# A change to a kernel

A Trainium2 kernel in raw Bass. Each change is traced through the code before it is run; then its result is given, and at the end why.

## The inputs

From the reference program:

~~~python
D_MODEL = 1024
BATCH = 1
SEQ = 512
DEPTH = 2
CHUNK = 64
HGRN_BLOCK = 16
SB_BLOCK = 128
N_EVEN = (DEPTH + 1) // 2
N_ODD = DEPTH // 2
A_HEADS = 4
A_DK = 128
A_DV = 128
A_QK = A_HEADS * A_DK
A_V = A_HEADS * A_DV
B_HEADS = 4
B_HD = 128
B_WIDTH = B_HEADS * B_HD
P_EVEN = 2 * A_QK + 2 * A_V + 3 * B_WIDTH
MIX_EVEN = A_V + B_WIDTH
C_HEADS = 8
C_DQK = 64
C_DV = 128
C_QK = C_HEADS * C_DQK
C_V = C_HEADS * C_DV
C_CONV = 4
P_ODD = 2 * C_QK + 2 * C_V + 2 * C_HEADS
FFN_DIM = 2816
FFN_CONV = 3
EPS = 1e-6
DEPTH_2 = 1
HEAD_DIM = 64
N_HEADS = D_MODEL // HEAD_DIM
N_HEADS_A = N_HEADS // 2
N_HEADS_B = N_HEADS - N_HEADS_A
DILATED_CONFIGS = ((128, 1), (512, 4), (2048, 16))
BLOCK = 128
KV_RANK = D_MODEL // 8
IDX_HEADS = 8
IDX_DIM = 64
IDX_SCALE = (IDX_HEADS * IDX_DIM) ** -0.5
TOPK_MAX = 256
D_FF = -(-8 * D_MODEL // (3 * 256)) * 256
D_IN = sum(SPLITS)
_drawn_inputs = setup_inputs
def setup_inputs(seed=0):
    out = dict(first_inputs(seed))
    for name, value in second_inputs(seed + 1).items():
        if name != "x":
            out[name + "_2"] = value
    return out
def setup_inputs(seed=0):
    import zlib
    import numpy as np
    out = dict(_drawn_inputs(seed))
    spreads = {}
    factors = {'norm_mix_g': 4.187,
     'norm_ffn_g': 4.337,
     'hgrn_norm_g': 7.382,
     'odd_conv_b': 7.48,
     'odd_norm_g': 8.0,
     'ffn_conv_b': 5.152,
     'b_ada_2': 3.361,
     'g_attn_2': 3.771,
     'kv_norm_g_2': 8.0,
     'g_ffn_2': 8.0,
     'g_final_2': 2.791}
    for name, (base, spread) in spreads.items():
        noise = np.random.default_rng([zlib.crc32(name.encode()), seed]).standard_normal(out[name].shape)
        drawn = base * np.exp(spread * noise) if base else spread * noise
        out[name] = jnp.asarray(drawn.astype(out[name].dtype))
    for name, factor in factors.items():
        out[name] = (out[name] * factor).astype(out[name].dtype)
    return out
~~~

## The kernel

This version passes the check below. Parts that the changes do not touch are left out, as marked.

~~~python
from contextlib import ExitStack
import numpy as np
import concourse.bass as bass
from concourse import mybir
F32 = mybir.dt.float32
F32R = mybir.dt.float32r
U8 = mybir.dt.uint8
ALU = mybir.AluOpType
ACT = mybir.ActivationFunctionType
ds = bass.ds
P = 128
D = 1024
T = 512
KT = D // P
NTB = T // P
# ... lines 16 to 21 left out
TRI = sum(T - P * i for i in range(NTB))
# ... lines 23 to 39 left out
N0, G0 = {}, {}
# ... lines 41 to 66 left out
CONST = [("ident", 128), ("ones", 128), ("neg_incl", 128), ("neg_ones", 128), ("after", 128),
# ... lines 68 to 74 left out
def constants():
# ... lines 76 to 78 left out
    c[:, CST["ident"]:][:, :128] = (p == f)
# ... lines 80 to 87 left out
    mult = (dist >= 0) * ((dist <= 128).astype(int) + (dist % 4 == 0) + (dist % 16 == 0))
# ... lines 89 to 114 left out
def build(nc, x_in, wstream, adastream, c_in, cols_in, const_in, mask_in, gatew_in, wuk_in, wuv_in, out):
    with ExitStack() as ctx:
# ... lines 117 to 132 left out
        sqt = sb("sq_tile", [P, 2, T])
        sqacc = sb("sq_acc", [P, T])
# ... lines 135 to 138 left out
        G = [ctx.enter_context(nc.psum_tensor(f"gemm{i}", [P, T], F32)) for i in range(4)]
# ... lines 140 to 142 left out
        def const(name, n=128, rows=P):
            return cst[0:rows, CST[name]:CST[name] + n]
        def col(name, i=0, n=1):
            return cols[:, ds(COL[name] + i, n)]
        with ExitStack() as r:
            Hhi = sb("h_hi", [P, KT, T], F32R, r)
            Hlo = sb("h_lo", [P, KT, T], F32R, r)
# ... lines 150 to 155 left out
        with ExitStack() as r:
# ... lines 157 to 165 left out
            E1 = [QKP[:, TRI * i:TRI * i + TRI] for i in range(3)]
            PP = [work[:].rearrange("p a t -> p (a t)")[:, 0:TRI], PT[:, 12:16, :].rearrange("p a t -> p (a t)")[:, 0:TRI]]
# ... lines 168 to 175 left out
            def stick_parts(h):
                return [(slice(512 * b, min(512 * b + 512, TRI)), SETS[h][b][:, 0:512 if b < 2 else 256]) for b in range(3)]
        with ExitStack() as r:
            sb("o_over_h", [P, 2 * KT * T], F32, r)
            NUM = ada_raw[:].rearrange("p s (a t) -> p (s a) t", t=T)
            OE = sb("o_e", [P, 2, TRI], F32, r)
            OW = sb("o_w", [P, 2, TRI], F32, r)
# ... lines 183 to 200 left out
                GMR = sb("o_gm_hilo", [PAIR, T], F32R, gates)
                GIR = sb("o_gi_hilo", [PAIR, T], F32R, gates)
        with ExitStack() as r:
            sb("b_over_h", [P, 2 * KT * T], F32, r)
            T2 = sb("b_t2", [P, 18, T], F32, r)
            VA = sb("b_va", [P, NTB, T], F32, r)
            SC = sb("b_score", [P, TRI], F32, r)
            DL = sb("b_dist", [P, 1024], F32, r)
            BI = sb("b_bias", [P, 4, TRI], F32, r)
            zmem = ada_raw[:].rearrange("p s n -> p (s n)")
            Z = [zmem[:, TRI * i:TRI * i + TRI] for i in range(3)] + [cact[:].rearrange("p m n -> p (m n)")[:, 0:TRI]]
# ... lines 212 to 217 stand in the diff
            wirow = PS[0:8, 0, 0:T]
            top8 = sb("b_top8", [P, 24], F32, r)
            mx = sb("b_mx", [P, 16], F32, r)
            nmx = sb("b_nmx", [P, 16], F32, r)
            rsm = sb("b_rsm", [P, 16], F32, r)
            sm = sb("b_sm", [P, 16], F32, r)
        const_in_sem = sem("const_loaded")
        x_loaded = [sem(f"x_loaded{m}") for m in range(4)]
        cols_loaded = sem("cols_loaded")
        mask_loaded = sem("mask_loaded")
        c_loaded = [sem(f"c_loaded{m}") for m in range(2)]
# ... lines 229 to 238 left out
        gfree = [sem(f"gemm_free{i}") for i in range(4)]
# ... lines 240 to 248 left out
        hhi_ready = sem("h_hi_tiles")
        h_ready = sem("h_tiles")
# ... lines 251 to 257 left out
        S = {}
        def sig(name):
            if name not in S:
                S[name] = sem(name)
            return S[name]
        block = ctx.enter_context(nc.Block())
        FILL = {"even_in": 0, "even_out": 1, "ffn0": 2, "odd_in": 3, "odd_out": 4, "ffn1": 5,
                "idx_in": 6, "attn_out": 7, "ffn2": 8}
# ... lines 266 to 268 left out
        def _(sp):
            for m in range(2):
                sp.dma_start(X[:, 2 * m:2 * m + 2, :], x_in[:, 2 * m:2 * m + 2, :]).then_inc(x_loaded[m], 16)
            def ada(a, slot):
                sp.wait_ge(ada_used, a - ADA_SLOTS + 1)
                sp.dma_start(ada_raw[:, slot, :], adastream[ds(a, 1)].rearrange("a p n -> p (a n)")).then_inc(ada_loaded[slot], 16)
            def weights(n, slot, wait):
                if wait:
                    sp.wait_ge(w_split, n - RAW + 1)
                sp.dma_start(raw[:, slot, :], wstream[ds(n, 1)].rearrange("a p n -> p (a n)")).then_inc(raw_loaded[slot], 16)
# ... lines 279 to 307 left out
            sp.wait_ge(h_ready, KT * 5)
# ... lines 309 to 320 left out
        def _(pool):
            def split_at(n, it, u, wait):
# ... lines 323 to 329 left out
                pool.tensor_tensor(wlo[s][:], raw[:, u % RAW, :], whi[s][:].bitcast(F32), ALU.subtract).then_inc(w_split, 1)
# ... lines 331 to 340 left out
        def _(pe):
# ... lines 342 to 345 left out
            def tile_chunk(n, s, bank, uses):
                pe.wait_ge(w_split, n + 1)
                pe.wait_ge(gfree[bank], uses)
                for k in range(KT):
                    mm = three(G[bank][:], whi[s][:, k * P:(k + 1) * P], wlo[s][:, k * P:(k + 1) * P],
                               Hhi[:, k, :], Hlo[:, k, :], k == 0, k == KT - 1)
                mm.then_inc(pe_done, 1)
            def token_body(n, s0, uses, between=None):
                for u in range(4):
# ... lines 355 to 358 left out
                    for j in range(NTB):
                        if u == 0:
                            pe.wait_ge(gfree[j], uses[j])
                        for kk in range(2):
                            k = 2 * u + kk
                            a, b = Hhi[:, k, j * P:(j + 1) * P], Hlo[:, k, j * P:(j + 1) * P]
# ... lines 365 to 369 left out
            def first_tiles(phase, fill, count=2, before={}):
                for u in range(count):
                    pe.wait_ge(gfree[u], G0[phase][u])
                for k in range(KT):
                    if k in before:
                        before[k]()
                    pe.wait_ge(h_ready, KT * fill + k + 1)
# ... lines 377 to 396 left out
            def down(phase, p_fill):
                with pe.Fori(0, 2) as i:
                    c = 0
                    for m in range(4):
                        k = 0
                        pe.wait_ge(gfree[m], i + G0[phase][m])
# ... lines 403 to 460 left out
            def stick_z(h):
                if h == 0:
                    for u in (2, 3):
                        pe.wait_ge(gfree[u], G0["even_out"][u])
# ... lines 465 to 469 left out
                for u in range(2):
                    pe.wait_ge(gfree[u], G0["even_in"][u] + (6 + h if h < 2 else 9))
# ... lines 472 to 476 left out
                if h == 2:
                    pe.wait_ge(sig("stick_evict"), 1)
                    pe.wait_ge(gfree[1], G0["even_in"][1] + 9)
# ... lines 480 to 606 left out
            pe.wait_ge(h_ready, KT * FILL["even_out"] + 7)
# ... lines 608 to 624 left out
            def output_gate(c):
# ... lines 626 to 629 left out
                for k in range(KT):
                    mm = three(M[3][:], whi[n % SPL][:, k * P:(k + 1) * P], wlo[n % SPL][:, k * P:(k + 1) * P],
                               Hhi[:, k, :], Hlo[:, k, :], k == 0, k == KT - 1)
# ... lines 633 to 637 left out
            def mscores(h):
                rows = slice(64 * (h % 2), 64 * (h % 2) + 64)
                if h == 0:
                    for u in range(4):
                        pe.wait_ge(gfree[u], G0["odd_out"][u])
# ... lines 643 to 645 left out
                for i in range(NTB):
                    b, o = BANK_I[i]
                    mm = pe.matmul(G[b][:, o:o + T - P * i], QK[rows, 4 + h // 2, i * P:(i + 1) * P], QK[rows, h // 2, i * P:T],
# ... lines 649 to 664 left out
            def msquares(h):
                pe.matmul(M[0][0:8, :], head_row(h), sqt[:, h % 2, :], start=False, stop=True, tile_position=(0, 0),
# ... lines 667 to 706 left out
            for u in (2, 3):
                tile_chunk(N0["odd_out"] + u, (N0["odd_out"] + u) % SPL, u, G0["odd_out"][u])
            for u in range(4):
                tile_chunk(4 + N0["odd_out"] + u, (N0["odd_out"] + u) % SPL, u, 1 + G0["odd_out"][u])
# ... lines 711 to 720 left out
            for c in range(2, 6):
                tile_chunk(N0["idx_in"] + c, (N0["idx_in"] + c) % SPL, c % 4, G0["idx_in"][c % 4] + c // 4)
            def index_logits(h):
                rows = slice(64 * (h % 2), 64 * (h % 2) + 64)
                bk = M if h % 2 else G
                if h == 0:
                    for u in range(4):
                        pe.wait_ge(gfree[u], G0["attn_in"][u])
# ... lines 729 to 733 left out
                for j in range(NTB):
                    b, o = BANK_J[j]
                    mm = pe.matmul(bk[b][:, o:o + P * (j + 1)], T2[rows, h // 2, j * P:(j + 1) * P], T2[rows, 4, 0:P * (j + 1)],
# ... lines 737 to 739 left out
            for j in range(NTB):
                mm = pe.transpose(M[3][:, 8 * j:8 * j + 8], wirow[:, j * P:(j + 1) * P], const("ident")[0:8, 0:8])
# ... lines 742 to 746 left out
            for j in range(NTB):
                mm = pe.matmul(normps[:, j:j + 1], sqt[:, 0, j * P:(j + 1) * P], const("ones")[:, 0:1], start=True, stop=True)
            mm.then_inc(norm_sum, 1)
            def attn_tiles(first):
                for u in range(4):
                    tile_chunk(N0["attn_in"] + first + u, (N0["attn_in"] + u) % SPL, u, G0["attn_in"][u] + first // 4)
# ... lines 753 to 762 left out
            token_body(N0["attn_in"] + 8, N0["attn_in"] + 8, [g + 2 for g in G0["attn_in"]])
            def scores(p):
                if p == 0:
                    pe.wait_ge(sig("vb_copied"), 4)
                    pe.wait_ge(gfree[3], G0["attn_out"][3])
                else:
                    if p == 4:
                        pe.wait_ge(gfree[1], G0["attn_out"][1])
                    pe.wait_ge(sig("att_z"), 2 * p)
                q0, k0 = (10, 14) if p < 4 else (6, 0)
                for a, j in SCORE_ORDER:
                    rows = slice(64 * a, 64 * a + 64)
                    b, o = PAIR_J[a][j]
                    if (a, j) == (1, 1):
                        pe.wait_ge(sig("att_half"), p + 1)
                    mm = pe.matmul(SB5[b][:, o:o + P * (j + 1)], T2[rows, q0 + p % 4, j * P:(j + 1) * P],
                                   T2[rows, k0 + p % 4, 0:P * (j + 1)], start=True, stop=True)
                    if (a, j) == (0, 1):
# ... lines 781 to 806 stand in the diff
                        h = 2 * (p % 4) + a
                        mm = pe.matmul(G[2][64 * a:64 * a + 64, i * P:T], v[:, i, 64 * h:64 * h + 64],
                                       PS[:, a, OFF_I[i]:OFF_I[i] + T - P * i], start=(i == 0), stop=(i == NTB - 1))
                        if i == NTB - 1:
                            mm.then_inc(sig(f"att_o{a}"), 1)
            scores(0)
            for u in range(2):
                tile_chunk(N0["attn_in"] + 12 + u, (N0["attn_in"] + u) % SPL, u, G0["attn_in"][u] + 3)
            scores(1)
            for u in range(2):
                tile_chunk(N0["attn_in"] + 14 + u, (N0["attn_in"] + 2 + u) % SPL, u, G0["attn_in"][u] + 4)
            for p in range(8):
                turn(p, (0, 1))
# ... lines 820 to 826 stand in the diff
            down("down2", 2)
            norm(6)
        @block.vector
        def _(dve):
            link = Link(dve, dve_step)
            diags = [0]
            inverses_done = [0]
            def product_sum(w, c, start, total):
                dve.tensor_tensor_reduce(w, w, c, 1.0, start, ALU.mult, ALU.add, total).then_inc(ada_used, 1)
            def ada_chunks(q, turn, us, c):
                if us[0] == 0:
# ... lines 838 to 845 left out
            def residual(n, m, bank, gate):
                dve.wait_ge(pe_done, n + 1)
                dve.scalar_tensor_tensor(out=X[:, ds(m, 1), :].rearrange("p a t -> p (a t)"), in0=G[bank][:], scalar=modv[:, ds(gate + m, 1)],
                                         in1=X[:, ds(m, 1), :].rearrange("p a t -> p (a t)"), op0=ALU.mult, op1=ALU.add).then_inc(gfree[bank], 1)
            def add_square(r, m, slot, first):
                dve.wait_ge(sq_ready, m + KT * r + 1)
                if first:
                    ins = dve.tensor_copy(sqacc[:], sqt[:, slot, :])
                else:
                    dve.wait_ge(sq_added, m + KT * r)
                    ins = dve.tensor_tensor(sqacc[:], sqacc[:], sqt[:, slot, :], ALU.add)
                ins.then_inc(sq_added, 1)
            def inverse_rms(n, src):
                dve.wait_ge(rms_ready, src)
                return dve.reciprocal(rst[:, 0:n], rms[:, 0:n])
# ... lines 861 to 867 left out
            def norm(r, fill, g, shift_scale, first_gain=None):
# ... lines 869 to 871 left out
                link(dve.scalar_tensor_tensor(out=a, in0=modv[:, shift_scale[1]:shift_scale[1] + 8], scalar=1.0, in1=g,
# ... lines 873 to 875 left out
                else:
# ... lines 877 to 879 left out
                    link(dve.tensor_tensor(a, a, first_gain, ALU.mult))
                    link(dve.tensor_tensor(rst[:, 4:8], rst[:, 0:4], rst[:, 0:4], ALU.mult))
                    dve.tensor_tensor(rst[:, 4:8], rst[:, 4:8], normps[:, 4:8], ALU.mult).then_inc(sig("second_mean"), 1)
                    dve.wait_ge(rms_ready, rms_n[0])
                    link(dve.reciprocal(rst[:, 8:12], rms[:, 8:12]))
# ... lines 885 to 889 left out
                def low(k):
                    dve.wait_ge(hhi_ready, KT * fill + k + 1)
                    b = shift_scale[0] + k
                    dve.scalar_tensor_tensor(out=Hlo[:, k, :], in0=work[:, k % 4, :], scalar=modv[:, b:b + 1],
                                             in1=Hhi[:, k, :].bitcast(F32), op0=ALU.add, op1=ALU.subtract).then_inc(h_ready, 1)
# ... lines 895 to 900 left out
            for bank in range(4):
                dve.memset(rms[:, bank:bank + 1], 0.0).then_inc(gfree[bank], 1)
            dve.memset(sqacc[:], 1.0).then_inc(sig("ones_set"), 1)
# ... lines 904 to 911 left out
            def first_low(k):
                dve.wait_ge(hhi_ready, k + 1)
                dve.tensor_tensor(Hlo[:, k, :], work[:, k % 4, :], Hhi[:, k, :].bitcast(F32), ALU.subtract).then_inc(h_ready, 1)
# ... lines 915 to 943 left out
            def stick_p(h):
# ... lines 945 to 952 left out
                link(ins)
                for i in range(NTB):
                    o = slice(OFF_I[i], OFF_I[i] + P)
                    ins = dve.tensor_tensor(PP[h % 2][:, o], PP[h % 2][:, o], const("after"), ALU.mult)
                ins.then_inc(sig("stick_p"), 1)
            def stick_mask(h):
                dve.wait_ge(sig("stick_exp"), h + 1)
                for i in range(NTB):
                    ins = dve.copy_predicated(E1[h % 3][:, OFF_I[i]:OFF_I[i] + P], masks[:, 9, :], const("zero"))
# ... lines 962 to 969 left out
            link(dve.tensor_tensor(QP, QA, GD, ALU.mult))
            def halves(ap, B):
                return ap.rearrange("p h t -> p (h t)").rearrange("p (n two b) -> p n two b", two=2, b=B)
            def update(B):
                g, hh = halves(GD, B), halves(HG[:], B)
                n = 2048 // (2 * B)
                tot_odd = g[:, :, 1, B - 1:B].broadcast_to([P, n, B])
                tot_even = g[:, :, 0, B - 1:B].broadcast_to([P, n, B])
                link(dve.tensor_tensor(hh[:, :, 0, :], hh[:, :, 0, :], tot_odd, ALU.mult))
                link(dve.tensor_tensor(g[:, :, 1, :], g[:, :, 1, :], tot_even, ALU.mult))
# ... lines 980 to 1015 left out
            dve.reciprocal(rst[:, 0:16], rms[:, 0:16]).then_inc(sig("hgrn_inverse"), 1)
# ... lines 1017 to 1028 left out
            def stick_low(k, src):
                dve.wait_ge(hhi_ready, KT * 1 + k + 1)
                dve.tensor_tensor(Hlo[:, k, :], src, Hhi[:, k, :].bitcast(F32), ALU.subtract).then_inc(h_ready, 1)
# ... lines 1032 to 1047 left out
            def split_out(h):
                dve.wait_ge(hhi_ready, KT * 4 + h + 1)
                dve.tensor_tensor(Hlo[:, h, :], work[:, h % 4, :], Hhi[:, h, :].bitcast(F32), ALU.subtract).then_inc(h_ready, 1)
# ... lines 1051 to 1064 left out
            def add_square_prev(r, m):
                dve.wait_ge(sq_ready, KT * r + m + 1)
                dve.wait_ge(sq_added, KT * r + m)
                dve.tensor_tensor(sqacc[:], sqacc[:], sqt[:, m % 2, :], ALU.add).then_inc(sq_added, 1)
            def clear_squares():
                dve.memset(sqacc[:], 0.0).then_inc(sq_added, 1)
# ... lines 1071 to 1073 left out
            def ffn(phase, f, conv, group=None, turn=0, c=None, groups=11):
                def bodies(begin, end, ada):
                    with dve.Fori(begin, end) as i:
                        for jj in range(2):
# ... lines 1078 to 1080 left out
                            if conv is not None:
# ... lines 1082 to 1085 left out
                                dve.scalar_tensor_tensor(out=y[:, 2:T], in0=G[2 * jj][:, 0:T - 2], scalar=cols[:, ds(2 * i + conv + jj, 1)],
                                                         in1=y[:, 2:T], op0=ALU.mult, op1=ALU.add).then_inc(gfree[2 * jj], 1)
                            dve.wait_ge(z_ready, 2 * i + FT * f + jj + 1)
                            dve.wait_ge(pe_done, 4 * i + N0[phase] + 2 * jj + 2)
                            dve.tensor_tensor(work[:, 2 + jj, :], y, G[2 * jj + 1][:], ALU.mult).then_inc(gfree[2 * jj + 1], 1)
                            dve.wait_ge(phi_ready, 2 * i + FT * f + jj + 1)
                            dve.tensor_tensor(Plo[:, ds(2 * i + jj, 1), :].rearrange("p a t -> p (a t)"), work[:, 2 + jj, :],
                                              Phi[:, ds(2 * i + jj, 1), :].rearrange("p a t -> p (a t)").bitcast(F32),
                                              ALU.subtract).then_inc(p_ready, 1)
# ... lines 1095 to 1122 left out
            dve.tensor_tensor(gw_lo[:], gw_f[:], gw_hi[:].bitcast(F32), ALU.subtract).then_inc(sig("gw_split"), 1)
            dve.tensor_copy(SELR[:], SEL).then_inc(sig("sel_ready"), 1)
            with dve.Fori(0, 2) as i:
                link.inside(i, 8)
                for u in range(4):
                    y = QK[:, ds(4 * i + u, 1), :].rearrange("p a t -> p (a t)")
                    dve.wait_ge(sig("oy"), 4 * i + u + 1)
                    for tap in range(3):
# ... lines 1131 to 1135 left out
                        else:
                            ins.then_inc(gfree[u], 1)
# ... lines 1138 to 1142 left out
            link(dve.memset(GM[:], 1.0))
            link(dve.tensor_tensor_scan(GB[:], GM[:], GF[:], 0.0, ALU.mult, ALU.add))
            dve.tensor_tensor(GA[:], GI[:], GB[:], ALU.subtract).then_inc(sig("gate_scans"), 1)
            dve.wait_ge(sig("gate_scans"), 1)
            link(dve.tensor_tensor_scan(GM[:], GA[:], GA[:], 0.0, ALU.max, ALU.max))
            dve.tensor_tensor(GE[:], GM[:], GB[:], ALU.add).then_inc(sig("gate_m"), 1)
            dve.wait_ge(sig("gate_m"), 1)
            link(dve.tensor_scalar(GM[:], GM[:], -1.0, None, ALU.mult))
            def pair_rows(pair, rows):
                link(dve.memset(pair[:].bitcast(F32), 0.0))
                link(dve.tensor_copy(pair[0:8, :], rows))
                return dve.tensor_tensor(pair[32:PAIR, :], rows, pair[0:8, :].bitcast(F32), ALU.subtract)
# ... lines 1155 to 1166 left out
            def mweights(h):
# ... lines 1168 to 1178 left out
                for i in range(NTB):
                    ins = dve.copy_predicated(w[:, OFF_I[i]:OFF_I[i] + P], masks[:, 10, :], const("zero"))
                ins.then_inc(sig("mw"), 1)
            def mweight_sum(h):
# ... lines 1183 to 1185 left out
                link(dve.tensor_tensor(total[:, P:T], w[:, OFF_I[0] + P:OFF_I[0] + T], w[:, OFF_I[1]:OFF_I[1] + T - P], ALU.add))
                link(dve.tensor_tensor(total[:, 2 * P:T], total[:, 2 * P:T], w[:, OFF_I[2]:OFF_I[2] + T - 2 * P], ALU.add))
# ... lines 1188 to 1193 left out
            def variances(turn, heads):
                dve.wait_ge(sig("mabs"), turn)
                link(dve.tensor_tensor(GB[:], GB[:], GE[:], ALU.max))
                link(dve.scalar_tensor_tensor(out=GB[:], in0=GB[:], scalar=EPS * P, in1=GB[:], op0=ALU.mult, op1=ALU.mult))
                dve.wait_ge(sig("mss"), heads)
                dve.tensor_tensor(GB[:], GB[:], M[0][0:8, :], ALU.add).then_inc(sig("mvar"), 1)
            def inverses(turn, pair):
                dve.wait_ge(sig("mrms"), turn)
                link(dve.reciprocal(GM[:], GA[:]))
                pair_rows(pair, GM[:]).then_inc(sig("minv"), 1)
            def normed_head(h):
                dve.wait_ge(sig("minv_bc"), h + 1)
                dve.wait_ge(sig("my"), h + 1)
                if h >= 4:
                    dve.wait_ge(h_ready, KT * 4 + h - 3)
# ... lines 1209 to 1242 left out
            def seg(j, n=None):
                return slice(OFF_J[j], OFF_J[j] + (P * (j + 1) if n is None else n))
            dve.wait_ge(sig("wi_ready"), 1)
            for h in range(8):
# ... lines 1247 to 1249 left out
                for j in range(NTB):
                    w = wi[:, 8 * j + h:8 * j + h + 1]
                    if h == 0:
                        ins = dve.tensor_scalar(SC[:, seg(j)], Z[h % 2][:, seg(j)], w, None, ALU.mult)
                    else:
                        ins = dve.scalar_tensor_tensor(out=SC[:, seg(j)], in0=Z[h % 2][:, seg(j)], scalar=w, in1=SC[:, seg(j)],
# ... lines 1256 to 1260 left out
            for j in range(NTB):
                o = OFF_J[j] + P * j
                ins = dve.copy_predicated(SC[:, o:o + P], masks[:, 8, :], const("neg"))
            link(ins)
            def largest(rounds):
                with dve.Fori(0, rounds) as i:
                    link.inside(i, 2)
                    for j in range(1, NTB):
                        ins = dve.max(top8[:, 8 * j - 8:8 * j], SC[:, seg(j)])
                    link(ins)
                    dve.tensor_copy(rms[:, 31:32], cols[:, 0:1])
                    for j in range(1, NTB):
                        ins = dve.match_replace(SC[:, seg(j)], top8[:, 8 * j - 8:8 * j], SC[:, seg(j)], TAKEN)
                    link(ins)
                link.left(rounds, 2)
            largest(EARLY_ROUNDS)
            spread()
            link(dve.tensor_tensor(T2[:, 5, :], T2[:, 5, :], rstdps[:], ALU.mult))
            dve.tensor_scalar(T2[:, 5, :], T2[:, 5, :], col("kv_g"), None, ALU.mult).then_inc(sig("ckv_n"), 1)
            largest(TOPK // 8 - EARLY_ROUNDS)
            dve.tensor_scalar(SC[:, seg(0)], SC[:, seg(0)], 0.5 * NEG, NEG, ALU.is_lt, ALU.mult)
            for j in range(1, NTB):
                ins = dve.tensor_scalar(SC[:, seg(j)], SC[:, seg(j)], 0.5 * TAKEN, NEG, ALU.is_gt, ALU.mult)
            link(ins)
            def bias(g):
                if g < 8:
                    dve.scalar_tensor_tensor(out=BI[:, g % 4, 0:T], in0=DL[:, 0:T], scalar=-SLOPE_A[g], in1=DL[:, T:2 * T],
                                             op0=ALU.mult, op1=ALU.add).then_inc(sig("att_b"), 1)
                else:
                    for j in range(NTB):
                        ins = dve.scalar_tensor_tensor(out=BI[:, g % 4, seg(j)], in0=DL[:, 384 - P * j:T], scalar=-SLOPE_B[g - 8],
                                                       in1=SC[:, seg(j)], op0=ALU.mult, op1=ALU.add)
                    ins.then_inc(sig("att_b"), 1)
            def logits(g):
                q = 4 * (g % 4)
# ... lines 1296 to 1302 stand in the diff
                    ins = dve.tensor_tensor_reduce(Z[g % 4][:, seg(j)], SB5[b][:, o:o + P * (j + 1)], bi, 1.0, TAKEN, ALU.add, ALU.max,
                                                   mx[:, q + j:q + j + 1])
# ... lines 1305 to 1339 stand in the diff
            norm(6, 8, col("g_ffn", 0, 8), (120, 128))
            ffn("ffn2", 2, None)
            down("down2", 6, 136)
            normed_x(7, col("g_final", 0, 8))
        @block.scalar
        def _(act):
            link = Link(act, act_step)
            nrm = [0]
            scaled = [0]
            def square(m, slot):
                act.activation(sqt[:, slot, :], X[:, ds(m, 1), :].rearrange("p a t -> p (a t)"), ACT.Square).then_inc(sq_ready, 1)
# ... lines 1351 to 1357 left out
            def high_tiles(shift):
                for k in range(KT):
                    act.wait_ge(t_ready, scaled[0] + k + 1)
                    act.activation(Hhi[:, k, :], work[:, k % 4, :], ACT.Identity, bias=modv[:, shift + k:shift + k + 1]).then_inc(hhi_ready, 1)
# ... lines 1362 to 1380 left out
            for k in range(KT):
                act.wait_ge(sig("first_gain"), k + 1)
                act.wait_ge(sig("first_scaled"), k + 1)
                if k >= 4:
                    act.wait_ge(h_ready, k - 3)
                link(act.activation(work[:, k % 4, :], XN[:, k, :], ACT.Identity, scale=acol[:, k:k + 1], bias=modv[:, k:k + 1]))
                act.activation(Hhi[:, k, :], work[:, k % 4, :], ACT.Copy).then_inc(hhi_ready, 1)
            act.wait_ge(c_loaded[1], 16)
            act.activation(cact[:, 1, :], cact[:, 1, :], ACT.Silu).then_inc(cact_ready, 1)
            def empty(c, tile, scale=1.0):
                act.wait_ge(pe_done, N0["even_in"] + c + 1)
                act.activation(PT[:, tile, :], G[c % 4][:], ACT.Copy, scale=scale).then_inc(gfree[c % 4], 1)
            for c in range(8):
                empty(c, 8 + c)
            for u in range(4):
                act.wait_ge(gfree[u], G0["even_in"][u] + 2)
# ... lines 1397 to 1399 left out
            act.activation(rms[:, 30:31], cols[:, 0:1], ACT.Copy).then_inc(sig("lvl_qk"), 1)
            act.activation(KP, KK[:], ACT.Copy).then_inc(sig("kp_init"), 1)
            def tokens(i, c):
                act.wait_ge(pe_done, N0["even_in"] + c)
                for j in range(4):
                    act.activation(VT[:, i, j, :], G[j][:], ACT.Copy).then_inc(gfree[j], 1)
            def head_tile(c):
                act.wait_ge(pe_done, N0["even_in"] + 20 + c + 1)
                act.activation(PT[:, c // 2 + 4 * (c % 2), :], G[c % 2][:], ACT.Copy, scale=1.0 if c % 2 else float(P) ** -0.5).then_inc(gfree[c % 2], 1)
            def stick_soft(h):
# ... lines 1410 to 1417 left out
                link(ins)
                link(act.activation(E1[h % 3], E1[h % 3], ACT.Exp, scale=-1.0))
# ... lines 1420 to 1427 left out
            def between_blocks(L):
# ... lines 1429 to 1431 left out
                for h in range(4):
                    act.wait_ge(sig("lvl_mm"), (18 if L == 8 else 22) + h + 1)
                    if L == 8:
                        act.activation(AO8[:, h, :], M[h][:, 0:256], ACT.Copy).then_inc(sig("lvl_copied"), 1)
                    else:
                        act.activation(AO9[:, h, :], M[h][:], ACT.Copy).then_inc(sig("lvl_copied"), 1)
            def scan_copy(h):
# ... lines 1439 to 1441 left out
                act.activation(sqt[:, h % 2, :], M[h % 3][:], ACT.Square).then_inc(sig("hgrn_sq"), 1)
                act.activation(PT[:, 8 + h, :], M[h % 3][:], ACT.Copy).then_inc(sig("hgrn_copied"), 1)
# ... lines 1444 to 1446 left out
            for u in range(4):
                act.wait_ge(gfree[u], G0["even_in"][u] + 4)
            link(act.activation(PT[:, 16:20, :], PT[:, 16:20, :], ACT.Silu))
# ... lines 1450 to 1469 left out
            act.activation(PT[:, 0, :], SETS[0][0][:], ACT.Copy).then_inc(sig("stick_evict"), 1)
# ... lines 1471 to 1473 left out
            def stick_high(k, src):
                act.activation(Hhi[:, k, :], src, ACT.Copy).then_inc(hhi_ready, 1)
# ... lines 1476 to 1493 left out
            def squares(r, phase, gain=None):
                act.preload_act_table(ACT.Sqrt)
                with act.Fori(0, 2) as i:
                    for u in range(4):
                        act.wait_ge(gfree[u], i + G0[phase][u] + 1)
# ... lines 1499 to 1506 left out
            def ffn(phase, f, taps, bias):
                with act.Fori(0, 11) as i:
                    for jj in range(2):
# ... lines 1510 to 1512 left out
                        act.wait_ge(gfree[2 * jj + 1], i + G0[phase][2 * jj + 1])
                        if taps is not None:
                            act.activation(y, G[2 * jj][:], ACT.Identity, bias=cols[:, ds(j + bias, 1)],
                                           scale=cols[:, ds(j + taps + 2 * FT, 1)]).then_inc(y_ready, 1)
                            act.wait_ge(gfree[2 * jj], i + G0[phase][2 * jj] + 1)
                            act.activation(y, y, ACT.Gelu_apprx_tanh).then_inc(z_ready, 1)
                        else:
                            act.activation(y, G[2 * jj][:], ACT.Silu).then_inc(z_ready, 1)
                            act.wait_ge(z_ready, j + FT * f + 1)
                            act.activation(rms[:, 30 + jj:31 + jj], y[:, 0:1], ACT.Copy).then_inc(gfree[2 * jj], 1)
                        act.wait_ge(gfree[2 * jj + 1], i + G0[phase][2 * jj + 1] + 1)
                        act.activation(Phi[:, ds(j, 1), :].rearrange("p a t -> p (a t)"), work[:, 2 + jj, :], ACT.Copy).then_inc(phi_ready, 1)
# ... lines 1525 to 1538 left out
            for u in range(4):
                act.wait_ge(gfree[u], G0["odd_in"][u] + 2)
# ... lines 1541 to 1544 left out
            act.activation(GF[:], M[2][32:40, :], ACT.Copy).then_inc(sig("gate_copied"), 1)
            act.wait_ge(sig("gate_bias"), 1)
            act.preload_act_table_set("natural_log_exp_and_others")
            link(act.activation(GE[:], GF[:], ACT.Abs))
            link(act.activation(GE[:], GE[:], ACT.Exp, scale=-1.0))
# ... lines 1550 to 1552 left out
            with act.Fori(0, 2) as i:
                act.wait_ge(pe_done, 4 * i + N0["odd_in"] + 12)
                for j in range(4):
                    act.activation(OV[:, j, ds(512 * i, 512)], G[j][:], ACT.Copy).then_inc(gfree[j], 1)
# ... lines 1557 to 1559 left out
            def numerators(h):
# ... lines 1561 to 1563 left out
                act.activation(sqt[:, h % 2, :], G[3][:], ACT.Square).then_inc(sig("msq"), 1)
                act.activation(NUM[:, h, :], G[3][:], ACT.Copy).then_inc(sig("mnum"), 1)
# ... lines 1566 to 1575 left out
            def head_high(h):
                act.wait_ge(sig("mixo"), h + 1)
                act.activation(Hhi[:, h, :], work[:, h % 4, :], ACT.Copy).then_inc(hhi_ready, 1)
# ... lines 1579 to 1610 left out
            for c in range(6):
                act.wait_ge(pe_done, N0["idx_in"] + c + 1)
                if c == 5:
                    link(act.activation(sqt[:, 0, :], G[1][:], ACT.Square))
                if c == 4:
                    act.activation(T2[0:64, 4, :], G[0][0:64, :], ACT.Copy)
                    act.activation(T2[64:128, 4, :], G[0][0:64, :], ACT.Copy)
                    act.activation(wirow, G[0][64:72, :], ACT.Copy, scale=IDX_SCALE).then_inc(gfree[0], 1)
                else:
                    act.activation(T2[:, c, :], G[c % 4][:], ACT.Copy).then_inc(gfree[c % 4], 1)
            act.activation(rms[:, 30:31], cols[:, 0:1], ACT.Copy).then_inc(sig("ckv_sq"), 1)
            act.wait_ge(sig("wi_t"), 1)
            act.activation(wi[:], M[3][:, 0:32], ACT.Copy).then_inc(sig("wi_ready"), 1)
            for h in range(8):
# ... lines 1625 to 1628 left out
                act.activation(Z[h % 2][:, 0:512], bk[0][:], ACT.Relu)
                act.activation(Z[h % 2][:, 512:1024], bk[1][:], ACT.Relu)
                act.activation(Z[h % 2][:, 1024:TRI], bk[2][:, 0:256], ACT.Relu).then_inc(sig("ix_relu"), 1)
# ... lines 1632 to 1634 left out
            def evict(chunk, bank, tile, scale=1.0):
                act.wait_ge(pe_done, N0["attn_in"] + chunk + 1)
                act.activation(T2[:, tile, :], G[bank][:], ACT.Copy, scale=scale).then_inc(gfree[bank], 1)
# ... lines 1638 to 1641 left out
            for u in range(4):
                act.wait_ge(sig("kb_mm"), u + 1)
                act.activation(T2[:, u, :], M[u][:], ACT.Copy).then_inc(sig("kb_copied"), 1)
            for j in range(NTB):
                act.wait_ge(sig("vb_mm"), j + 1)
                act.activation(VB[:, j, :], M[j][:], ACT.Copy).then_inc(sig("vb_copied"), 1)
            act.wait_ge(pe_done, N0["attn_in"] + 12)
            for j in range(4):
                act.activation(VA[:, j, :], G[j][:], ACT.Copy).then_inc(gfree[j], 1)
            def exps(g):
                act.wait_ge(sig("att_m"), g + 1)
                for j in range(NTB):
                    o = slice(OFF_J[j], OFF_J[j] + P * (j + 1))
# ... lines 1655 to 1677 stand in the diff
                evict(12 + u, u % 2, 6 + u, 0.125)
# ... lines 1679 to 1688 stand in the diff
            squares(6, "down2")
            root()
    return nc
def tile_chunks(w):
    m = w.shape[1] // 128
    return w.reshape(8, 128, m, 128).transpose(2, 1, 0, 3).reshape(m, 128, 1024)
def token_chunks(w):
    g = w.shape[1] // 512
    return w.reshape(4, 2, 128, g, 512).transpose(3, 0, 2, 1, 4).reshape(4 * g, 128, 1024)
def down_chunks(w):
    t = w.reshape(FT, 128, 8, 128).transpose(2, 1, 0, 3)
# ... lines 1700 to 1704 left out
def prepare(i):
# ... lines 1706 to 1743 left out
    return {
        "x_in": np.ascontiguousarray(i["x"][0].T.reshape(8, 128, 512).transpose(1, 0, 2)),
        "wstream": wstream, "adastream": adastream, "c_in": np.ascontiguousarray(np.broadcast_to(crow, (128, 2, 1024))), "cols_in": cols, "const_in": c, "mask_in": m,
# ... lines 1747 to 1760 left out
~~~

## The check

Each version is built for the chip and then run in the instruction-level simulator with its race detector on. The run must end, and the outputs must be finite and agree with the reference within bounds. A version can fail by a data race, a semaphore race, a deadlock, NaN or inf, wrong values, a read of memory that it has not written, or a refusal by the build. The simulator fills memory that was never written with NaN and refuses most reads of bytes that still belong to an earlier tile. The race detector takes semaphore waits and drains, with what follows from them, as order. Queue order serves between TensorE's matmuls and transposes, except in the row-tile case below; on another engine it does not order a compute instruction's write after an earlier compute instruction's read, whatever the distance. It also counts as data races, when nothing orders them, two engines on one PSUM bank and 32-partition quadrant, reads included; two matmuls from different row tiles of one tiling mode into one bank and quadrant; and two Pool instructions in which different Q7 cores both read or both write the same 16 partitions, the cores being counted from each operand's start partition. A wait on an engine's compute instruction covers its earlier compute instructions. Most reads of SBUF or PSUM bytes last written under another tensor's name are refused, padding included.

## Change 1, to the kernel above

~~~diff
--- before.py
+++ after.py
@@ -212,6 +212,7 @@
             PS = sb("b_pt", [P, 2, TRI], F32, r)
             VB = work
             SB5 = M + [G[3]]
+            rows = sqacc
             wuk = sb("b_wuk", [P, 4, P], F32, r)
             wuv = sb("b_wuv", [P, T], F32, r)
             wi = sb("b_wi", [P, 32], F32, r)
@@ -781,26 +782,38 @@
                         mm.then_inc(sig("att_half"), 1)
                     if j == 0:
                         mm.then_inc(sig(f"att_s{a}"), 1)
+            def slot(p, c):
+                n = 6 * p + c
+                if n < 2:
+                    pe.wait_ge(gfree[n], G0["attn_out"][n])
+                else:
+                    pe.wait_ge(sig("att_c"), n - 1)
             def turn(p, pieces):
                 for c in pieces:
-                    n = 5 * p + c
-                    pe.wait_ge(sig("att_p"), 2 * p + (1 if c < 2 else 2))
-                    if n < 2:
-                        pe.wait_ge(gfree[n], G0["attn_out"][n])
-                    else:
-                        pe.wait_ge(sig("att_c"), n - 1)
+                    pe.wait_ge(sig("att_e"), 2 * p + (1 if c < 2 else 2))
+                    slot(p, c)
                     for a, i, o in PIECES[c]:
                         z = Z[(2 * p + a) % 4]
                         for j in range(i, NTB):
-                            mm = pe.transpose(G[n % 2][:, o + P * (j - i):o + P * (j - i) + P],
+                            mm = pe.transpose(G[c % 2][:, o + P * (j - i):o + P * (j - i) + P],
                                               z[:, OFF_J[j] + i * P:OFF_J[j] + (i + 1) * P], const("ident"))
                     mm.then_inc(sig("att_t"), 1)
+            def inverse_rows(p):
+                pe.wait_ge(sig("att_r"), p + 1)
+                slot(p, 5)
+                for j in range(NTB):
+                    for a in range(2):
+                        q = 8 * (p % 2) + 4 * a + j
+                        mm = pe.matmul(G[1][64 * a:64 * a + 64, j * P:(j + 1) * P], rsm[:, q:q + 1].broadcast_to([P, 64]), const("ident"),
+                                       start=True, stop=True)
+                        if j == NTB - 1:
+                            mm.then_inc(sig("att_t") if a else sig("att_i0"), 1)
             def values(p):
                 if p == 0:
                     pe.wait_ge(gfree[2], G0["attn_out"][2])
                 else:
-                    pe.wait_ge(h_ready, 56 + p)
-                pe.wait_ge(sig("att_c"), 5 * p + 5)
+                    pe.wait_ge(sig("att_y"), p)
+                pe.wait_ge(sig("att_c"), 6 * p + 5)
                 v = VA if p < 4 else VB
                 for i in range(NTB):
                     for a in range(2):
@@ -820,7 +833,9 @@
                 if p + 2 < 8:
                     scores(p + 2)
                 turn(p, (2, 3, 4))
+                inverse_rows(p)
                 values(p)
+            pe.wait_ge(sig("att_c"), 48)
             tiles("attn_out", 2)
             norm(5)
             tiles("ffn2", 11)
@@ -1296,7 +1311,7 @@
                 dve.wait_ge(sig(f"att_s{g % 2}"), g // 2 + 1)
                 dve.wait_ge(sig("att_b"), g + 1)
                 if g >= 4:
-                    dve.wait_ge(sig("att_t"), 5 * (g // 2 - 2) + 5)
+                    dve.wait_ge(sig("att_t"), 6 * (g // 2 - 2) + 5)
                 for j in range(NTB):
                     b, o = PAIR_J[g % 2][j]
                     bi = BI[:, g % 4, 384 - P * j:T] if g < 8 else BI[:, g % 4, seg(j)]
@@ -1305,35 +1320,38 @@
                 ins.then_inc(sig("att_z"), 1)
                 dve.wait_ge(sig("att_z"), g + 1)
                 dve.tensor_scalar(nmx[:, q:q + 4], mx[:, q:q + 4], -1.0, None, ALU.mult).then_inc(sig("att_m"), 1)
-            def normalise(g):
-                dve.wait_ge(sig("att_e"), g + 1)
-                q = 4 * (g % 4)
-                link(dve.reciprocal(rsm[:, q:q + 4], sm[:, q:q + 4]))
-                for j in range(NTB):
-                    ins = dve.tensor_scalar(Z[g % 4][:, seg(j)], Z[g % 4][:, seg(j)], rsm[:, q + j:q + j + 1], None, ALU.mult)
-                ins.then_inc(sig("att_p"), 1)
+            def inverse_sums(p):
+                dve.wait_ge(sig("att_e"), 2 * p + 2)
+                q = 8 * (p % 2)
+                dve.reciprocal(rsm[:, q:q + 8], sm[:, q:q + 8]).then_inc(sig("att_r"), 1)
+            def normalised(p):
+                dve.wait_ge(sig("att_o0"), p + 1)
+                dve.wait_ge(sig("att_o1"), p + 1)
+                dve.wait_ge(sig("att_c"), 6 * p + 6)
+                dve.tensor_tensor(sqt[:, p % 2, :], G[2][:], rows[:], ALU.mult).then_inc(sig("att_y"), 1)
             def pair_low(k):
                 dve.wait_ge(hhi_ready, KT * 7 + k + 1)
-                dve.tensor_tensor(Hlo[:, k, :], G[2][:], Hhi[:, k, :].bitcast(F32), ALU.subtract).then_inc(h_ready, 1)
+                dve.tensor_tensor(Hlo[:, k, :], sqt[:, k % 2, :], Hhi[:, k, :].bitcast(F32), ALU.subtract).then_inc(h_ready, 1)
             for g in range(4):
                 bias(g)
-            logits(0)
-            logits(1)
-            normalise(0)
-            normalise(1)
-            logits(2)
-            logits(3)
+            for g in range(4):
+                logits(g)
+            inverse_sums(0)
             for p in range(8):
                 if p + 2 < 8:
                     bias(2 * p + 4)
+                if p >= 1:
+                    normalised(p - 1)
+                if p + 2 < 8:
                     bias(2 * p + 5)
                 if p >= 1:
                     pair_low(p - 1)
-                for a in range(2):
-                    if p + 1 < 8:
-                        normalise(2 * p + 2 + a)
-                    if p + 2 < 8:
-                        logits(2 * p + 4 + a)
+                if p + 1 < 8:
+                    inverse_sums(p + 1)
+                if p + 2 < 8:
+                    logits(2 * p + 4)
+                    logits(2 * p + 5)
+            normalised(7)
             pair_low(7)
             clear_squares()
             residual_tiles("attn_out", 5, 112)
@@ -1655,23 +1673,26 @@
                     q = 4 * (g % 4) + j
                     ins = act.activation(Z[g % 4][:, o], Z[g % 4][:, o], ACT.Exp, bias=nmx[:, q:q + 1], accum_out=sm[:, q:q + 1])
                 ins.then_inc(sig("att_e"), 1)
-            def copy_turned(p):
-                if p >= 1:
+            def copy_turned(p, pieces):
+                if p >= 1 and 0 in pieces:
                     act.wait_ge(sig("att_o0"), p)
                     act.wait_ge(sig("att_o1"), p)
-                for c in range(5):
-                    n = 5 * p + c
-                    act.wait_ge(sig("att_t"), n + 1)
+                for c in pieces:
+                    act.wait_ge(sig("att_t"), 6 * p + c + 1)
                     if c < 4:
                         dst = PS[:, c // 2, 512 * (c % 2):512 * (c % 2) + 512]
-                        ins = act.activation(dst, G[n % 2][:], ACT.Copy)
+                        ins = act.activation(dst, G[c % 2][:], ACT.Copy)
+                    elif c == 4:
+                        ins = act.activation(PS[:, :, 1024:TRI], G[0][:].rearrange("p (a t) -> p a t", a=2), ACT.Copy)
                     else:
-                        ins = act.activation(PS[:, :, 1024:TRI], G[n % 2][:].rearrange("p (a t) -> p a t", a=2), ACT.Copy)
+                        act.wait_ge(sig("att_i0"), p + 1)
+                        if p >= 1:
+                            act.wait_ge(sig("att_y"), p)
+                        ins = act.activation(rows[:], G[1][:], ACT.Copy)
                     ins.then_inc(sig("att_c"), 1)
             def pair_high(k):
-                act.wait_ge(sig("att_o0"), k + 1)
-                act.wait_ge(sig("att_o1"), k + 1)
-                act.activation(Hhi[:, k, :], G[2][:], ACT.Copy).then_inc(hhi_ready, 1)
+                act.wait_ge(sig("att_y"), k + 1)
+                act.activation(Hhi[:, k, :], sqt[:, k % 2, :], ACT.Copy).then_inc(hhi_ready, 1)
             exps(0)
             exps(1)
             for u in range(4):
@@ -1679,10 +1700,13 @@
             for p in range(8):
                 if p + 1 < 8:
                     exps(2 * p + 2)
-                copy_turned(p)
+                copy_turned(p, (0, 1))
                 if p + 1 < 8:
                     exps(2 * p + 3)
-                pair_high(p)
+                if p >= 1:
+                    pair_high(p - 1)
+                copy_turned(p, (2, 3, 4, 5))
+            pair_high(7)
             squares(5, "attn_out")
             norm(5, 8, 120, ACT.Silu)
             ffn("ffn2", 2, None, None)
~~~

### Trace

1. Inventory, in diff order.
   - `rows = sqacc` names an existing [128,512] SBUF tensor.
   - PE: `slot(p, c)` with n = 6p + c. `turn` waits `att_e` and writes `G[c % 2]`. New `inverse_rows` reads `rsm`, writes `G[1]` and increments `att_i0` and `att_t`. `values` waits `att_y` and `att_c` 6p+5. There is a closing wait for `att_c` 48.
   - DVE: the `att_t` count in `logits` changes from 5 to 6 per pair. `normalise` goes. `inverse_sums` (writes `rsm`, increments `att_r`) and `normalised` (reads `G[2]` and `rows`, writes `sqt`, increments `att_y`) arrive. `pair_low` reads `sqt`, and the loop is reordered.
   - ACT: `copy_turned` takes pieces, and c = 5 writes `rows`. `pair_high` reads `sqt` and comes one trip later.

2. Is the arithmetic the same? Z now goes unnormalised through the transposes and the product with v. In `inverse_rows` the output is sum over k of rsm[k,q]·ident[k,n] = rsm[n,q] on all 64 rows of half a. q = 8(p%2)+4a+j equals `exps`' 4(g%4)+j for g = 2p+a: p=3, a=1 gives 12+j both ways. Columns j·128.. are query block j, and `values` places queries along the free dimension (`i * P:T`). The factor 1/sum depends on the query only, so it can be applied after the product.

3. Is the new matmul legal? The stationary operand is [128,64] with step 0 and the moving one is [128,128]; the output is 64 partitions at 0 or 64 in one bank. `values` already writes outputs at those partitions. The Trainium skill allows a range of column steps around zero for fast weight load and states no bar to step 0. Each matmul has `start=True`, which clears bits, not data, over the bank and its quadrants. Nothing accumulates there and columns are disjoint, so cleared bits do no harm. Contraction is 128 rows in both halves, so there are no different row tiles.

4. Bank rotation. Since 6 is even, c % 2 equals n % 2. The previous use of the bank is n−2, emptied at `att_c` n−1.
   - p=0: c=0,1 wait `gfree`; c=2 waits 1, c=5 waits 4 (piece 3 out of `G[1]`).
   - p=3: c=0 is n=18 and waits 17, which is p=2's c=4 copied. c=1 waits 18, the rows copy.
   - p=7: c=5 is n=47 and waits 46.
   
   `pe.wait_ge(sig("att_c"), 48)` then covers the last `G[1]` read before `tiles("attn_out", 2)`.

5. `att_t` has five increments from `turn` and one from the a=1 half, all on PE in issue order. ACT waits 6p+c+1. For c=5 it also waits `att_i0` p+1, so both column halves are covered. `logits(g)` waits 6(g//2−2)+5: g=4 gives 5, g=15 gives 35, which covers all five pieces of the pair that last used that Z.

6. The removed waits need replacing.
   - `att_p` used to order Z's final write before the transposes. `exps` is now the last writer, and `att_e` 2p+1 or 2p+2 serves.
   - PE used to wait `h_ready` 56+p before overwriting `G[2]`, because both ACT and DVE read it. Only `normalised(p-1)` reads it now, and `att_y` p follows it. For p=0 the `gfree[2]` wait stands.

7. `rows` reuse. ACT's c=5 at p waits `att_y` p, so `normalised(p-1)` has read the old rows. `normalised(p)` waits `att_c` 6p+6, so the new copy has landed. Then `clear_squares` writes `sqacc` on DVE after a DVE read, where queue order alone does not count. `pair_low(7)` in between waits `hhi_ready` 64, which `pair_high(7)` gives after waiting `att_y` 8. That orders the read.

8. `sqt` slot reuse: does `normalised(p)` overwrite what p−2 still needs? `pair_high(p-2)` is on ACT before the copy that gives `att_c` 6p+6. `pair_low(p-2)` precedes `normalised(p-1)` on DVE; its `att_y` p is awaited by PE in `values(p)`, whose `att_o0`/`att_o1` are awaited by `normalised(p)`. Both reads are ordered. `pair_low` reads its own engine's write only after `hhi_ready`, which follows `att_y`. Afterwards `squares(5, ...)` waits `gfree[u]`, given by residuals that DVE issues after `pair_low(7)`.

9. Small tensors.
   - `inverse_sums(p)`, p≥2, overwrites `rsm` columns read by `inverse_rows(p-2)`. `normalised(p-2)` earlier in that trip waits `att_c` 6(p−2)+6, which follows those matmuls.
   - `sm`: `exps(2p+4)` waits `att_m` 2p+5, given after `inverse_sums(p)` on DVE.
   - `nmx` and `mx`: `logits(g)` waits `att_t`, PE waited `att_e`, and ACT waited `att_m` before that. A full chain.
   - `BI`: `logits` waits its own `att_z` before any later `bias` writes that slot.

10. Deadlock by hand.
    - Trip 0: DVE issues logits 0..3 (scores(1) waits `att_z` 2), then `inverse_sums(0)` after exps 0 and 1. ACT does exps(2), copies 0 and 1, exps(3). DVE's `inverse_sums(1)` follows exps(3). `logits(4)` needs scores(2) and `att_t` 5, and PE's c=4 needs copy 2, which depends on no DVE action after logits(3).
    - Trip p=3: DVE `normalised(2)` needs `att_o` 3 and `att_c` 18, both finishing ACT and PE trip 2; c=5 of trip 2 needs only `att_y` 2, from earlier in DVE's trip 2. `pair_low(2)` needs `pair_high(2)`, behind copies 0 and 1 of p=3 and exps(7), whose logits(7) was in DVE trip 1. `inverse_sums(4)` needs exps(9), whose logits(9) was in trip 2; PE's `turn` needs exps(6), long done.
    - Trip 7: no exps. `pair_high(6)` waits `att_y` 7 from `normalised(6)`. Then copies 2..5, `values(7)`, `normalised(7)`, `pair_high(7)`, `pair_low(7)`. No cycle.

11. Names and engines. `scores` and `index_logits` bind their own local `rows`, which does not touch the outer one. Any rebinding in unprinted lines cannot be judged. `normalised` has one PSUM input, `G[2]`, and ACT copies `G[1]` to SBUF; both are legal. `sqt` and `sqacc` were written earlier under their own names, and both are rewritten before each new read. The `Hhi` tile's last readers, chunks 14 and 15, precede `values(0)`, which precedes `att_y` 1. No space is added.

12. Weighing. No fault was found in data order, counts, banks or values. The riskiest new access is ACT's write of `rows` over the previous pair's, closed by `act.wait_ge(sig("att_y"), p)`; next is the `sqt` slot reuse, closed by the wait for `att_c` 6p + 6 and the `att_y` wait in `values`. The remaining doubt is the step-0 stationary operand. The forecast is that the version passes.

Verdict before the run: it passes the check (chance of passing: 87 in 100).

### Result

The version passed the check. It also gave the right result on a Trainium2 chip.

## Why change 1 passed

A near version failed with a data race:

~~~text
PsumBankConflict: PSUM bank conflict (core 0): Activation READ(gemm1) and the earlier PE WRITE(gemm1) both use PSUM bank 1, partitions 0-31, and nothing orders them: the earlier instruction is PE instruction #6256 and engine Activation is only synchronized with PE instructions through #6244.
Prior Instruction I-5332 :  PE Matmult out=[dt.float32@gemm1_set:[[512, 128], [1, 512]]] in=[dt.float32r@h_hi_set:[[4096, 128], [1, 512]], dt.float32r@w_hi3_set:[[1024, 128], [1, 128]]] start_tensor_calc=True stop_tensor_calc=False tile_size=(128, 128) tile_position=(0, 0) 
[cut]
~~~

From that version to this one:

~~~diff
--- before.py
+++ after.py
@@ -836,4 +836,5 @@
                 inverse_rows(p)
                 values(p)
+            pe.wait_ge(sig("att_c"), 48)
             tiles("attn_out", 2)
             norm(5)
~~~

The easiest place to break is the end of the loop, on PSUM bank 1. The new last user is ACT's `act.activation(rows[:], G[1][:], ACT.Copy)` for p=7, the 48th increment of `att_c`. `values(7)` waits only for `6 * p + 5` = 47, so it covers the G[0] piece (c=4) but not this copy. `gfree` does not count these copies, and the `h_ready` increments for the early k come from earlier pairs, so neither orders PE behind it.

`pe.wait_ge(sig("att_c"), 48)` does. The near version lacks exactly that line. Its message pairs an ACT read of `gemm1` with PE's earlier write #6256, a start matmul from `h_hi` and `w_hi3` over all 512 columns, with ACT ordered only through #6244. The write is likely the first one of `tiles("attn_out", 2)` into G[1] and the read likely the p=7 `rows` copy; the message names neither call.

Before the change, values waited for `5 * p + 5` = 40, all forty copies, so no closing wait was needed. The deciding rule is in the check's text and the message: two engines on one bank and quadrant need order, reads included. The Trainium skill also calls such a collision a hardware error. Here the passing version also ran right on a chip.

The trace in hindsight. The forecast was right. Step 4 decided it: it saw that the wait for 48 covers the last `G[1]` read before the projection tiles, which is the pair the near version lost.

Step 10 has two false points. "behind copies 0 and 1 of p=3 and exps(7), whose logits(7) was in DVE trip 1": in ACT's trip 3, pair_high(2) stands behind exps(8) and exps(9); logits(9) is in DVE trip 2. "c=5 of trip 2 needs only `att_y` 2": it also waits `att_t` 18 and `att_i0` 3, which rest on `att_r` 3 from DVE trip 1. Neither makes a cycle.

The doubt about the step-0 stationary operand is settled by the pass and the chip run.

To carry over. When a change adds a last user of a PSUM bank to a loop, recount whether the existing wait still covers that user, and check what orders the first writer after the loop.
